# A change to a kernel

A Trainium2 kernel in raw Bass. Each change is traced through the code before it is run; then its result is given, and at the end why.

## The inputs

From the reference program:

~~~python
D_MODEL = 1024
BATCH = 1
SEQ = 512
DEPTH = 1
PLE_DIM = 256
D_MIX = D_MODEL
W_GRP = D_MIX // 4
N_HEADS_GRP = 4
HEAD_DIM = W_GRP // N_HEADS_GRP
GMLP_CHUNK = 128
RGLRU_CONV = 4
RGLRU_C = 8.0
HGRN_CHUNK = 64
POOL_WINDOWS = (2, 4, 8, 16)
D_FF = 2816
FFN_CONV = 3
EPS = 1e-6
COLS_A = 2 * W_GRP
COLS_B = 2 * W_GRP
COLS_C = 4 * W_GRP
COLS_D = W_GRP
OFF_B = COLS_A
OFF_C = OFF_B + COLS_B
OFF_D = OFF_C + COLS_C
D_PROJ = OFF_D + COLS_D
DEPTH_2 = 2
HEAD_DIM_2 = 64
ATTN_Q_HEADS = 8
ATTN_KV_HEADS = 2
ATTN_GROUP = ATTN_Q_HEADS // ATTN_KV_HEADS
ATTN_WIDTH = ATTN_Q_HEADS * HEAD_DIM_2
ATTN_KV_WIDTH = ATTN_KV_HEADS * HEAD_DIM_2
WINDOW = 128
ATTN_BLOCK = 128
RWKV_HEADS = 8
RWKV_WIDTH = RWKV_HEADS * HEAD_DIM_2
DECAY_LORA = 64
ICLR_LORA = 64
GATE_LORA = 128
RWKV_SIZES = (RWKV_WIDTH, RWKV_WIDTH, RWKV_WIDTH, DECAY_LORA, ICLR_LORA, GATE_LORA)
RWKV_COLS = sum(RWKV_SIZES)
RWKV_LN_EPS = 64e-5
RET_HEADS = 8
RET_WIDTH = RET_HEADS * HEAD_DIM_2
RET_CHUNK = 128
def setup_inputs(seed=0):
    out = dict(first_inputs(seed))
    for name, value in second_inputs(seed + 1).items():
        if name != "x":
            out[name + "_2"] = value
    return out
def setup_inputs(seed=0):
    import zlib
    import numpy as np
    out = dict(_drawn_inputs(seed))
    spreads = {}
    factors = {'a_ln_g': 8.0,
     'a_ln_b': 7.787,
     'b_ba': 8.0,
     'b_bx': 8.0,
     'c_norm_g': 5.286,
     'norm2_g': 2.71,
     'norm3_g': 26.327,
     'attn_q_norm_g_2': 8.0,
     'attn_k_norm_g_2': 8.0,
     'attn_sinks_2': 147.906,
     'rwkv_w2_2': 8.0,
     'rwkv_a0_2': 3.614,
     'rwkv_k_k_2': 7.183,
     'rwkv_k_a_2': 5.912,
     'rwkv_lnx_g_2': 6.065,
     'rwkv_lnx_b_2': 5.984,
     'norm2_g_2': 2.706}
    for name, (base, spread) in spreads.items():
        noise = np.random.default_rng([zlib.crc32(name.encode()), seed]).standard_normal(out[name].shape)
        drawn = base * np.exp(spread * noise) if base else spread * noise
        out[name] = jnp.asarray(drawn.astype(out[name].dtype))
    for name, factor in factors.items():
        out[name] = (out[name] * factor).astype(out[name].dtype)
    return out
~~~

## The kernel

This version passes the check below. Parts that the changes do not touch are left out, as marked.

~~~python
from contextlib import ExitStack
import numpy as np
import concourse.bass as bass
from concourse import mybir
F32, F32R, U32 = mybir.dt.float32, mybir.dt.float32r, mybir.dt.uint32
ACT, ALU = mybir.ActivationFunctionType, mybir.AluOpType
AX = mybir.AxisListType
P = 128
T = 512
NT = T // P
D = 1024
DC = D // P
LAYERS = 2
HD = 64
CH = 64
FFC = 2816 // P
PARTS = (8, 8, 6)
EPS = 1e-6
LN_EPS = 64e-5
DECAY = float(np.exp(-0.5))
B1_IN, X_OUT, O_PAIRS, PE_PAIRS = 9, 4, 24, 8
FFN_PAIRS = sum(PARTS) + X_OUT * len(PARTS)
B1_PAIRS = B1_IN + 2 * X_OUT + FFN_PAIRS + PE_PAIRS
RW_PAIRS, RET_PAIRS, AT_PAIRS = 7, 8, 3
LAYER_PAIRS = RW_PAIRS + RET_PAIRS + AT_PAIRS + O_PAIRS + X_OUT + FFN_PAIRS
G_N1, G_N2, G_N3, G_FIN, G_L = 0, 1, 2, 3, 4
V_MU, V_W0, V_A0, V_KK, V_KA, V_RK, V_LNG, V_LNB, V_GQ, V_GK, V_SINK = 0, 14, 18, 22, 26, 30, 34, 38, 42, 43, 44
V_N = 52
U_CW, U_CB, U_BA, U_BX, U_LAM, U_CN, U_DS, U_FW, U_FB = 0, 8, 10, 12, 14, 16, 18, 20, 20 + 3 * 2 * FFC
U_N = U_FB + 2 * FFC
def shape_constants():
# ... lines 32 to 37 left out
    c["eps"] = np.tile(np.array([EPS, LN_EPS]), (P, 1))
# ... lines 39 to 62 left out
    c["reset64"] = np.tile((t % CH != 0) * 1.0, (P, 1))
    c["reset128"] = np.tile((t % P != 0) * 1.0, (P, 1))
# ... lines 65 to 72 left out
KEEP = [("ident", (P,)), ("headones", (P,)), ("ones", (P,)), ("eps", (2,)), ("gains", (9, DC)), ("vec2", (V_N,))]
FIRST = [("hgmask", (8, P)), ("reset128", (T,)), ("invcnt", (2, T)), ("causal", (P,)), ("vec1", (U_N,)),
         ("wa", (2, P)), ("wx", (2, P)), ("dw", (2, P)), ("ws", (4, P)), ("lng", (2 * P,)), ("lnb", (2 * P,)),
         ("bs", (2, P))]
RWKV = [("w2", (4, P)), ("a2", (4, P)), ("g2", (4, P)), ("rwmask", (2 * CH,)), ("lev", (6, CH)),
        ("ident64", (CH,)), ("reset64", (T,))]
RETAT = [("swap", (P,)), ("cos", (T,)), ("sin", (T,)), ("xi", (4, P)), ("dmat", (2, 4, P)), ("zeta", (8,)), ("cdecay", (4,)),
         ("atmask", (NT, 2 * P))]
def build(nc, dram, out):
    ctx = ExitStack()
    with ctx:
        at = [16512]
        def place(name, shape, dt=F32, offset=None):
            n = 4 * int(np.prod(shape))
            if offset is None:
                offset = at[0]
                at[0] += (n + 31) // 32 * 32
            return nc.alloc_sbuf_tensor_at(name, [P, *shape], dt, offset=offset), offset
# ... lines 91 to 99 left out
        K = {}
# ... lines 101 to 112 left out
        KH_LEV, KV_LEV = 2, 4
        def states(n):
            return z[:, 8 + n // 2, (n % 2) * 2 * P:(n % 2 + 1) * 2 * P]
# ... lines 116 to 131 left out
        y1_lo, _ = place("y1_lo", (4, T), F32R, offset=rw_at + C4)
        z_at, _ = place("z_at", (6, T), offset=rw_at + 2 * C4)
        y2_hi, _ = place("y2_hi", (4, T), F32R, offset=rt_at)
        y2_lo, _ = place("y2_lo", (4, T), F32R, offset=rt_at + C4)
# ... lines 136 to 170 left out
        an = {}
# ... lines 172 to 181 left out
        acc = [ctx.enter_context(nc.psum_tensor(f"acc{s}", [P, T], F32)) for s in range(2)]
        bank = [ctx.enter_context(nc.psum_tensor(f"bank{s}", [P, T], F32)) for s in range(6)]
        def sem(name):
            return ctx.enter_context(nc.semaphore(name))
# ... lines 186 to 203 left out
        s2 = {n: sem("rw_" + n) for n in (
            "z", "lora_in", "wa", "sig", "kks", "L", "exp", "nrm_in", "nrm", "rn", "root", "kh", "ops", "tr", "tok",
            "sc", "scev", "g1", "tl", "y", "yi", "g", "xt", "gev", "w", "wev", "au", "auev", "tq", "tev", "qev", "dd", "y0", "st",
            "yo", "gd", "ysq", "yvar", "yroot", "gate", "done")}
        s3 = {n: sem("rt_" + n) for n in (
            "z", "sw", "vT", "rot", "sc", "st", "ktr", "kz", "vt", "o", "rev", "osb", "osum", "root", "silu", "done")}
        s4 = {n: sem("an_" + n) for n in (
            "sq", "ss", "root", "kn", "kc", "sc", "mx", "p", "pn", "pT", "pTe", "o", "done")}
        o_gate, o_sig = sem("o_gate"), sem("o_sig")
        load_wait = 16
        def bc(ap, n):
            return ap.unsqueeze(2).to_broadcast([ap.shape[0], ap.shape[1], n])
        def mid(ap, n):
            return ap.unsqueeze(1).to_broadcast([ap.shape[0], n, ap.shape[1]])
        def r3(ap, k):
            return ap.rearrange("p (a b) -> p a b", a=k)
        def bits(ap):
            return ap.bitcast(F32)
        def tile_of(t, a, k, n):
            return t[:, a:a + k, bass.ts(n, P)]
        block = ctx.enter_context(nc.Block())
        @block.sync
        def _(sp):
            def load(pairs, names, I0, index=None, from_pair=0):
                def one(i):
                    for s in range(2):
                        src = dram[names[s]] if index is None else dram[names[s]][index]
                        n = src.shape[-1]
                        sp.wait_ge(w_split[s], I0 + i + 1)
                        sp.sem_inc(pe_turn, 1)
                        sp.dma_start(raw[:, s, 0:n], src[i + from_pair, s] if len(src.shape) == 4 else src[i + from_pair]).then_inc(raw_in[s], 16)
                with sp.Fori(0, pairs) as i:
                    one(i)
            for name, _ in KEEP[:-1]:
                sp.dma_start(K[name][:], dram[name]).then_inc(keep_in, 16)
            I = 0
# ... lines 240 to 254 left out
            with sp.Fori(0, LAYERS) as l:
                I = B1_PAIRS + l * LAYER_PAIRS
# ... lines 257 to 259 left out
                for n, name in ((RW_PAIRS, "w2_rw"), (RET_PAIRS, "w2_ret"), (AT_PAIRS, "w2_at")):
                    load(n, (name, name), I, l); I = I + n
                sp.wait_ge(s2["done"], l * NT + NT)
                sp.sem_inc(pe_turn, 1)
                for name, _ in RETAT:
# ... lines 265 to 275 left out
        def _(pool):
            for s in range(2):
                pool.sem_inc(w_split[s], 1)
            def high_part(s, I, n):
                pool.wait_ge(raw_in[s], 16 * (I + 1))
                pool.wait_ge(hi_done[s], I + 1)
                pool.sem_inc(pool_turn, 1)
                nc.gpsimd.tensor_scalar(w_hi[:, s, 0:n], raw[:, s, 0:n], 1.0, 0.0, ALU.mult, ALU.add).then_inc(w_half[s], 1)
            def low_part(s, I, n):
                pool.wait_ge(slot_done[s], I + 1)
                pool.sem_inc(pool_turn, 1)
                pool.drain()
                nc.gpsimd.tensor_tensor(w_lo[:, s, 0:n], raw[:, s, 0:n], bits(w_hi[:, s, 0:n]),
                                        ALU.subtract).then_inc(w_split[s], 1)
            def split_pair(widths, I):
                for s in range(2):
                    high_part(s, I, widths[s] * P)
                    low_part(s, I, widths[s] * P)
            def split(pairs, widths, I0):
                with pool.Fori(0, pairs) as i:
                    split_pair(widths, I0 + i)
            def ffn_split(I):
                for n in PARTS:
                    split(n, (DC, DC), I); I = I + n
                    split(X_OUT, (n, n), I); I = I + X_OUT
                return I
# ... lines 302 to 318 left out
            A, B = (z[:, s:s + 3, :].rearrange("p (s t) c -> p s (t c)", s=1)[:, 0, 0:2 * (T + 16)].rearrange("p (j c) -> p j c", j=2)
# ... lines 320 to 323 left out
            def kept(dst, src):
                nc.gpsimd.tensor_scalar(dst, src, 1.0, 0.0, ALU.mult, ALU.add)
            def double(dst, src, w, rows, j):
                tt(dst[rows, j, 16:16 + T], src[rows, j, 16:16 + T], src[rows, j, 16 - w:16 - w + T], ALU.add)
# ... lines 328 to 354 left out
            I = ffn_split(B1_IN + 2 * X_OUT)
            split(PE_PAIRS, (DC, 2), I)
            with pool.Fori(0, LAYERS) as l:
                I = B1_PAIRS + l * LAYER_PAIRS
# ... lines 359 to 390 left out
        def _(pe):
# ... lines 392 to 394 left out
            def mm(o, a, b, first, last, shared=False):
                return nc.tensor.matmul(o, a, b, start=first, stop=last, skip_group_check=shared)
# ... lines 397 to 429 left out
            def normed(pairs, I, count, stat):
                late(0, I, xg, full, xg_ready, count)
                stats(stat)
                slot(1, I, xg, full)
                slots(pairs - 1, I + 1, xg, full)
            def three(s, a, k, first, last):
                w = slice(k * P, (k + 1) * P)
                mm(acc[s][:], w_hi[:, s, w], a[0][:, k, :], first, False)
                hi_pass = mm(acc[s][:], w_hi[:, s, w], a[1][:, k, :], False, False)
                return hi_pass, mm(acc[s][:], w_lo[:, s, w], a[0][:, k, :], False, last)
# ... lines 440 to 462 left out
            def slots(pairs, I0, a, chunks):
                with pe.Fori(0, pairs) as i:
                    for s in range(2):
                        slot(s, I0 + i, a, chunks)
# ... lines 467 to 469 left out
            def stats(count):
                pe.wait_ge(sumsq_ready, count)
                pe.sem_inc(pe_turn, 1)
                mm(bank[5][:], K["ones"][:], sumsq[:], True, True).then_inc(stat_ready, 1)
            def feed_forward(I, hid0, xg0, stat, ahead=0):
                for k, n in enumerate(PARTS):
                    if k == 0:
                        normed(n, I, xg0, stat)
                    else:
                        slots(n, I, xg, full)
                    I = I + n
                    hid_slots(I, n, hid0 + sum(PARTS[:k]), ahead and ahead - n); I = I + X_OUT
                return I
            def head_sums(o, v):
                return mm(o, K["headones"][:], v, True, True)
# ... lines 485 to 488 left out
            def pair(i):
                for s in range(2):
                    slot(s, i, xg, full)
            def transposed(b, src):
                for n in range(NT):
                    for c in range(2):
                        last = nc.tensor.transpose(bank[b + n // 2][:, (2 * (n % 2) + c) * P:(2 * (n % 2) + c + 1) * P],
                                                   src[:, c, n * P:(n + 1) * P], K["ident"][:])
                last.then_inc(s1["vT"], 1)
# ... lines 498 to 594 left out
            I = feed_forward(B1_IN + 2 * X_OUT, 0, DC, 2, 10)
# ... lines 596 to 602 left out
            with pe.Fori(0, LAYERS) as l:
                I = B1_PAIRS + l * LAYER_PAIRS
                def after(name, j, k, per):
                    pe.wait_ge(s2[name], l * 4 * per + j * per + k)
                    pe.sem_inc(pe_turn, 1)
# ... lines 608 to 626 left out
                def chunk(n, c):
                    return slice(n * P + c * CH, n * P + (c + 1) * CH)
                def col(n):
                    return slice(n * CH, (n + 1) * CH)
                def other(p, c):
                    return half[c if p == 0 else 1 - c]
                def lora(j):
                    mm(bank[0][:], K["w2"][:, j, :], z_rw[:, 12, :], True, True)
                    mm(bank[5][:], K["a2"][:, j, :], z_rw[:, 12, :], True, True).then_inc(s2["wa"], 1)
                def sums(j, k):
                    if k == 3:
                        after("kks", j, 1, 1)
                        after("nrm_in", j, 1, 1)
                    to, frm, at = bank[k // 2], rw[("sq", "bon")[k // 2]], slice(k % 2 * 2 * P, (k % 2 + 1) * 2 * P)
                    last = head_sums(to[:, at], frm[:, at])
                    if k == 0:
                        last.then_inc(s2["nrm"], 1)
                def variance(j):
                    after("ysq", j, 1, 1)
                    head_sums(bank[3][:], rw["Lr"][:]).then_inc(s2["yvar"], 1)
                    mm(bank[2][:], K["g2"][:, j, :], z_rw[:, 13, :], True, True).then_inc(s2["gate"], 1)
                def rwkv_pair(j):
                    F = I + 2 * j
                    G, X, Y, AU, AW, SCB, SCK = (rw[k] for k in ("G", "X", "Y", "AU", "AW", "SCB", "SCK"))
                    passes = 0
                    def fill(k):
                        nonlocal passes
                        while k:
                            s, lo = passes // 24, passes % 24
                            n = min(k, 24 - lo)
                            part(s % 2, F + s // 2, lo, lo + n)
                            passes, k = passes + n, k - n
# ... lines 659 to 793 left out
                I = I + RW_PAIRS
                for j in range(4):
                    rwkv_pair(j)
                I = I + RET_PAIRS
                def query_sums(i):
                    pe.wait_ge(s4["sq"], AT_PAIRS * l + i + 1)
                    pe.sem_inc(pe_turn, 1)
                    for c in range(2 * i, 2 * i + 2):
                        last = head_sums(bank[c][:], an["sq"][:, c, :])
                    last.then_inc(s4["ss"], 1)
                def key_sums():
                    pe.wait_ge(s4["sq"], AT_PAIRS * l + AT_PAIRS)
                    pe.sem_inc(pe_turn, 1)
                    head_sums(bank[4][:], an["sq"][:, 4, :])
                    for n in range(NT):
                        last = nc.tensor.transpose(bank[5][:, n * P:(n + 1) * P], z_at[:, 5, n * P:(n + 1) * P], K["ident"][:])
                    last.then_inc(s4["ss"], 1)
                slot(0, I, xg, full)
# ... lines 812 to 816 left out
                slot(0, I + 2, xg, full)
                after("done", 3, 1, 1)
                query_sums(1)
                slot(1, I + 2, xg, full)
                I = I + AT_PAIRS
                pe.wait_ge(s4["root"], AT_PAIRS * l + 1)
                pe.sem_inc(pe_turn, 1)
                pe.wait_ge(s2["done"], l * NT + NT)
                pe.sem_inc(pe_turn, 1)
                pe.wait_ge(retat_in, load_wait * len(RETAT) * (l + 1))
                pe.sem_inc(pe_turn, 1)
                O = I
                def after(sems, name, n, k=1, per=1):
                    pe.wait_ge(sems[name], (l * NT + n) * per + k)
                    pe.sem_inc(pe_turn, 1)
                def rotate(n):
                    after(s3, "rev", n)
                    mm(bank[0][:], K["swap"][:], tile_of(z_rt, 0, 4, n), True, True)
                    mm(bank[1][:], K["swap"][:], tile_of(z_rt, 4, 4, n), True, True).then_inc(s3["sw"], 1)
                def values(n):
                    if n == 0:
                        pe.wait_ge(s4["root"], AT_PAIRS * l + AT_PAIRS)
                        pe.sem_inc(pe_turn, 1)
                    for j in range(4):
                        last = nc.tensor.transpose(bank[5][:, j * P:(j + 1) * P], z_rt[:, 12 + j, n * P:(n + 1) * P], K["ident"][:])
                    last.then_inc(s3["vT"], 1)
                def attend(n):
                    after(s4, "kc", n)
                    for j in range(4):
                        for p in range(2):
                            r = slice(p * HD, (p + 1) * HD)
                            last = mm(bank[2 * p + j // 2][:, (j % 2) * 2 * P:(j % 2 + 1) * 2 * P], z_at[r, j, n * P:(n + 1) * P],
                                      an["k"][r, j // 2, n * P:(n + 2) * P], True, True)
                    last.then_inc(s4["sc"], 1)
                rotate(0)
                for n in range(NT):
                    F = O + 2 * n
# ... lines 854 to 863 left out
                            r = slice(p * HD, (p + 1) * HD)
                            mm(bank[2 + p][:, j * P:(j + 1) * P], rt["kr"][r, j, :], rt["qr"][r, j, :], True, True)
                    if n > 0:
                        after(s3, "root", n - 1)
                    for j in range(4):
                        last = nc.tensor.transpose(bank[4][:, j * P:(j + 1) * P], rt["kr"][:, j, :], K["ident"][:])
                    last.then_inc(s3["sc"], 1)
                    slot(1, F, y1, four)
                    after(s3, "kz", n)
                    after(s3, "vt", n)
                    for j in range(4):
                        js = slice(j * P, (j + 1) * P)
                        mm(bank[0][:, js], rt["R"][:, j, :], rt["qx"][:, j, :], j == 0, False, True)
                    for h in range(8):
                        j, p = h // 2, h % 2
                        mm(bank[0][p * HD:(p + 1) * HD, j * P:(j + 1) * P], rt["vt"][:, h * HD:(h + 1) * HD],
                           rt["ST"][:, p, j, :], False, h == 7, True)
                    for j in range(4):
                        js = slice(j * P, (j + 1) * P)
                        last = mm(bank[1][:, js], rt["kz"][:, js], rt["vt"][:, js], True, True)
                    last.then_inc(s3["o"], 1)
                    slot(0, F + 1, xg, full)
                    after(s3, "osb", n)
                    head_sums(bank[4][:], rt["sq"][:].rearrange("p a b -> p (a b)")).then_inc(s3["osum"], 1)
                    if n < NT - 1:
                        rotate(n + 1)
                        values(n + 1)
                    else:
                        after(s3, "rev", NT)
                        attend(0)
                    slot(1, F + 1, y1, four)
                I = O + 2 * NT
                for n in range(NT):
                    F = I + 2 * n
                    slot(0, F, xg, full)
                    if n == 0:
                        pe.wait_ge(s3["done"], l * NT + NT)
                        pe.sem_inc(pe_turn, 1)
                    slot(1, F, y2, four)
                    slot(0, F + 1, xg, full)
                    for p in range(2):
                        after(s4, "pn", n, p + 1, 2)
                        for j in range(4):
                            for b in range(2):
                                last = nc.tensor.transpose(bank[2 * p + j // 2][:, (2 * (j % 2) + b) * P:(2 * (j % 2) + b + 1) * P],
                                                           an["s"][:, p, j, b * P:(b + 1) * P], K["ident"][:])
                        last.then_inc(s4["pT"], 1)
                    slot(1, F + 1, y2, four)
                    after(s4, "pTe", n)
                    if n < NT - 1:
                        attend(n + 1)
                    for h in range(8):
                        j, p = h // 2, h % 2
                        kv = h // 4
                        for b in range(2):
                            last = mm(bank[4][p * HD:(p + 1) * HD, j * P:(j + 1) * P], an["v"][:, b, kv * HD:(kv + 1) * HD],
                                      an["pT"][:, 4 * p + j, b, :], b == 0, b == 1)
                    last.then_inc(s4["o"], 1)
                I = I + 2 * NT
                slot(0, I, xg, full)
                pe.wait_ge(s4["done"], l * NT + NT)
                pe.sem_inc(pe_turn, 1)
                slot(1, I, y1, four)
                with pe.Fori(1, DC) as j:
                    slot(0, I + j, xg, full)
                    slot(1, I + j, y1, four)
                I = I + DC
                hid0 = FFC + l * (DC + FFC)
                hid_slots(I, DC, hid0); I = I + X_OUT
                feed_forward(I, hid0 + DC, DC * (2 * l + 4), 2 * l + 6)
        @block.vector
        def _(dve):
            v = nc.vector
            for s in range(2):
                dve.sem_inc(acc_free[s], 1)
            def tt(o, a, b, op=ALU.mult):
                return v.tensor_tensor(o, a, b, op)
            def done(s, I):
                dve.wait_ge(slot_done[s], I + 2)
            def splitted(hi, lo, src):
                v.tensor_copy(hi, src)
                dve.drain()
                return tt(lo, src, bits(hi), ALU.subtract)
            def gain_of(g, j):
                return K["gains"][:, g, bass.ds(j, 1)]
            def norm_end(count_root):
                dve.drain()
                dve.sem_inc(sumsq_ready, 1)
                dve.wait_ge(root_ready, count_root)
                dve.sem_inc(dve_turn, 1)
            def add_to_x(I0, rounds=None, final=False):
                def low_half(j):
                    dve.wait_ge(hi_ready, rounds + j + 1)
                    tt(sumsq[:], sumsq[:], bank[2 + j % 2][:], ALU.add)
                    tt(xg_lo[:, j, :], bank[j % 2][:], bits(xg_hi[:, j, :]), ALU.subtract).then_inc(xg_ready, 1)
                if rounds is not None:
                    v.memset(sumsq[:], 0.0)
                for j in range(DC):
                    done(j % 2, I0 + j // 2)
                    tt(x[:, j, :], x[:, j, :], acc[j % 2][:], ALU.add).then_inc(acc_free[j % 2], 1)
                    dve.drain()
                    if final:
                        dve.sem_inc(x_final, 1)
# ... lines 967 to 973 left out
            def scaled(s, I, dst):
                done(s, I)
                return tt(dst, acc[s][:], rstd[:])
            def hidden(j, gate, val, h=None):
                h = ffn["h"][:] if h is None else h
                tt(h, gate, val)
                dve.drain()
                splitted(hid_hi[:, j, :], hid_lo[:, j, :], h).then_inc(hid_ready, 1)
# ... lines 982 to 996 left out
            def ms(ap, val=0.0):
                return v.memset(ap, val)
# ... lines 999 to 1013 left out
            def take(i, dst):
                for s in range(2):
                    scaled(s, i, dst[:, s, :]).then_inc(acc_free[s], 1)
                dve.drain()
                dve.sem_inc(s1["z"], 1)
# ... lines 1019 to 1022 left out
            def col(k):
                return vec[:, k:k + 1]
# ... lines 1025 to 1129 left out
            def decays(lev):
                m, e = 1 << lev, m1[("ta", "tf")[lev % 2]]
                for j in range(2):
                    lj = lf[:, j, :].rearrange("p (b m) -> p b m", m=2 * m)
                    tt(e[:, j, :].rearrange("p (b m) -> p b m", m=2 * m), lj, lj[:, :, m - 1:m].to_broadcast([P, T // (2 * m), 2 * m]), ALU.subtract)
                dve.drain()
                dve.sem_inc(s1["ex"], 1)
            def decayed(lev):
                m, e, k = 1 << lev, m1[("ta", "tf")[lev % 2]], lev % 2
                for second, dst, src in ((1, ("tb", "tg")[k], z[:, 6:8, :]), (0, ("tc", "th")[k], m1["te"][:])):
                    o, a, b = m1[dst][:], e[:], src
                    if lev >= 2:
                        o, a, b = (t.rearrange("p j (b s m) -> p (j b) s m", s=2, m=m)[:, :, second, :] for t in (o, a, b))
                    tt(o, a, b)
                dve.drain()
            def chosen(lev):
                for half in range(2):
                    dve.wait_ge(s1["sc"], 2 * lev + half + 1)
                    for p in range(2):
                        v.copy_predicated(att[:, half, p], mid(K["hgmask"][:, lev, :], 4), r3(bank[2 * half + p][:], 4))
                    dve.drain()
                    dve.sem_inc(s1["scev"], 1)
# ... lines 1152 to 1168 left out
            def partial(i):
                for s in range(2):
                    done(s, B1_IN + i)
                    tt(x[:, 2 * i + s, :], x[:, 2 * i + s, :], acc[s][:], ALU.add).then_inc(acc_free[s], 1)
            decays(0)
# ... lines 1174 to 1261 left out
            def embedding_gate(j):
                scaled(0, I + j, ffn["t"][:]).then_inc(acc_free[0], 1)
                dve.drain()
                dve.sem_inc(h_pre, 1)
            def embedding(j):
                dve.wait_ge(h_act, FFC + j + 1)
                done(1, I + j)
                tt(bank[1][:], acc[1][:], ffn["act"][:]).then_inc(acc_free[1], 1)
                dve.drain()
                tt(x[:, j, :], x[:, j, :], bank[1][:], ALU.add)
                dve.drain()
                dve.sem_inc(x_ready, 1)
            def squares(j, count):
                dve.wait_ge(hi_ready, 3 * DC + count)
                tt(sumsq[:], sumsq[:], bank[2 + j % 2][:], ALU.add)
                tt(sumsq_fin, sumsq_fin, bank[4 - 4 * (j % 2)][:], ALU.add)
            def low_half(c, count):
                dve.wait_ge(hi_ready, 3 * DC + count)
                v.scalar_tensor_tensor(xg_lo[:, c, :], x[:, c, :], K["gains"][:, G_L, c:c + 1], bits(xg_hi[:, c, :]),
                                       ALU.mult, ALU.subtract).then_inc(xg_ready, 1)
# ... lines 1282 to 1302 left out
            def pcol(k, n=4):
                return vec2[:, k:k + n]
            with dve.Fori(0, LAYERS) as l:
                I = B1_PAIRS + l * LAYER_PAIRS
# ... lines 1307 to 1312 left out
                def shifted(i, s, j):
                    h, zj = bank[2 + s], z_rw[:, j, :]
                    scaled(s, I + i, h[:]).then_inc(acc_free[s], 1)
                    dve.drain()
                    v.tensor_scalar(zj, h[:], rw["stay"][:, j:j + 1], None, ALU.mult)
                    dve.drain()
                    v.scalar_tensor_tensor(zj[:, 1:T], h[:, 0:T - 1], pcol(V_MU + j, 1), zj[:, 1:T], ALU.mult, ALU.add)
                    dve.drain()
                def after(name, j, k, per):
                    dve.wait_ge(s2[name], l * 4 * per + j * per + k)
                def say(name, k=1):
                    dve.drain()
                    dve.sem_inc(s2[name], k)
                def in_chunks(ap):
                    return ap.rearrange("p (i t) -> p i t", t=CH)
                kk, sq, kp, ra, Lr, Dl, eM, bon = (rw[k][:] for k in ("kk", "sq", "kp", "a", "Lr", "Dl", "eM", "bon"))
                A_, R_ = rw["AR"][:, :, 0, :], rw["AR"][:, :, 1, :]
# ... lines 1330 to 1351 left out
                def gated(j):
                    zk = z_rw[:, 4 + j, :]
                    after("yroot", j, 1, 1)
                    dve.sem_inc(dve_turn, 1)
                    v.scalar_tensor_tensor(zk, zk, pcol(V_LNG + j, 1), Lr, ALU.mult, ALU.mult)
                    dve.drain()
                    v.scalar_tensor_tensor(zk, zk, pcol(V_LNB + j, 1), z_rw[:, j, :], ALU.add, ALU.add)
                    dve.drain()
                    after("gate", j, 1, 1)
                    tt(zk, zk, bank[2][:])
                    say("gd")
                def high(j):
                    v.tensor_copy(y1_hi[:, j, :], z_rw[:, 4 + j, :])
                    dve.drain()
                def low(j):
                    tt(y1_lo[:, j, :], z_rw[:, 4 + j, :], bits(y1_hi[:, j, :]), ALU.subtract)
                    say("done")
                def norms(j):
                    after("nrm", j, 1, 1)
                    dve.sem_inc(dve_turn, 1)
                    v.tensor_scalar(bank[0][:], bank[0][:], 1e-24, None, ALU.max)
                    say("rn")
                def rwkv_pair(j):
                    F = I + 2 * j
                    def take(s, k):
                        scaled(s, F + k, z_rt[:, 4 * j + 2 * k + s, :]).then_inc(acc_free[s], 1)
                    def key_scores(p):
                        tt(rw["SCK"][:, p].rearrange("p n s t -> p n (s t)"), r3(bank[(5, 0)[p]][:], NT), mid(K["rwmask"][:], NT))
                        say("scev")
# ... lines 1381 to 1453 left out
                    v.tensor_copy(rw["S"][:, 1, :], bank[2][:, 0:HD])
# ... lines 1455 to 1464 left out
                        v.scalar_tensor_tensor(rw["S"][:, i + 1, :], rw["S"][:, i, :], rw["pc"][:, n, c:c + 1],
                                               bank[2 + c][:, n * HD:(n + 1) * HD], ALU.mult, ALU.add)
# ... lines 1467 to 1486 left out
                I = I + RW_PAIRS
                for j in range(4):
                    rwkv_pair(j)
                I = I + RET_PAIRS
                ms(an["k"][:, :, 0:P])
                def normalise_queries(i):
                    dve.wait_ge(s4["root"], AT_PAIRS * l + i + 1)
                    for c in (2 * i, 2 * i + 1):
                        v.scalar_tensor_tensor(z_at[:, c, :], z_at[:, c, :], pcol(V_GQ, 1), an["rs"][:, c, :], ALU.mult, ALU.mult)
                for i in range(AT_PAIRS):
                    for s in range(2):
                        scaled(s, I + i, z_at[:, 2 * i + s, :]).then_inc(acc_free[s], 1)
                    if i == 0:
                        gated(3)
# ... lines 1501 to 1503 left out
                    for c in (2 * i, 2 * i + 1):
                        if c < 5:
                            tt(an["sq"][:, c, :], z_at[:, c, :], z_at[:, c, :])
                    dve.drain()
                    dve.sem_inc(s4["sq"], 1)
                    if i > 0:
                        normalise_queries(i - 1)
                I = I + AT_PAIRS
                def gate(i, first):
                    scaled(0, first + i, ffn["t"][:]).then_inc(acc_free[0], 1)
                    dve.drain()
                    dve.sem_inc(o_gate, 1)
                def branch(i, first, dst):
                    dve.wait_ge(o_sig, l * O_PAIRS + i + 1)
                    done(1, first + i)
                    tt(dst, acc[1][:], ffn["act"][:]).then_inc(acc_free[1], 1)
                    dve.drain()
                O = I
# ... lines 1522 to 1525 left out
                def after(sems, name, n, k=1, per=1):
                    dve.wait_ge(sems[name], (l * NT + n) * per + k)
                def say(sems, name):
                    dve.drain()
                    dve.sem_inc(sems[name], 1)
# ... lines 1531 to 1546 left out
                for n in range(NT):
# ... lines 1548 to 1554 left out
                    for kv in (1, 0):
                        r, at_n = slice(kv * HD, (kv + 1) * HD), slice(n * P + P, n * P + 2 * P)
                        v.scalar_tensor_tensor(an["k"][r, kv, at_n], z_at[r, 4, n * P:(n + 1) * P], vec2[r, V_GK:V_GK + 1],
                                               an["k"][r, 0, at_n], ALU.mult, ALU.mult)
                    dve.drain()
# ... lines 1560 to 1565 left out
                    tt(rt["sq"][:], rt["o"][:], rt["o"][:])
                    say(s3, "osb")
                    for p in range(2):
                        r = slice(p * HD, (p + 1) * HD)
                        tt(rt["R"][r, :, r], rt["R"][r, :, r], r3(bank[1][r, :], 4)[:, :, r], ALU.add)
                    say(s3, "rev")
                    gate(2 * n + 1, O)
                    if n < NT - 1:
                        rotated(n + 1)
                    after(s3, "root", n)
                    tt(rt["o"][:], rt["o"][:], rt["sq"][:])
                    dve.drain()
                    after(s3, "silu", n)
                    tt(rt["o"][:], rt["o"][:], rt["gs"][:])
                    dve.drain()
                    splitted(tile_of(y2_hi, 0, 4, n), tile_of(y2_lo, 0, 4, n), rt["o"][:])
                    branch(2 * n + 1, O, mixed[:, 2 * n + 1, :])
                    say(s3, "done")
                ms(an["v"][:])
                dve.drain()
                def attended(n):
                    after(s4, "o", n)
                    v.tensor_copy(an["o"][:], r3(bank[4][:], 4))
                    dve.drain()
                    splitted(tile_of(y1_hi, 0, 4, n), tile_of(y1_lo, 0, 4, n), an["o"][:])
                    say(s4, "done")
                for n in range(NT):
                    def add_branch(k):
                        j = 2 * n + k
                        branch(DC + j, O, ffn["sq"][:])
                        tt(mixed[:, j, :], mixed[:, j, :], ffn["sq"][:], ALU.add)
                        dve.drain()
                    mask = K["atmask"][:, n, :]
                    after(s4, "sc", n)
                    for p in range(2):
                        hs = slice(4 * p, 4 * p + 4)
                        for b in range(2):
                            v.scalar_tensor_tensor(an["s"][:, p, 2 * b:2 * b + 2, :], r3(bank[2 * p + b][:], 2), HD ** -0.5, mid(mask, 2),
                                                   ALU.mult, ALU.add)
                        dve.drain()
                        v.tensor_reduce(an["mx"][:, hs], an["s"][:, p], AX.X, ALU.max)
                        dve.drain()
                        tt(an["mx"][:, hs], an["mx"][:, hs], pcol(V_SINK + 4 * p, 4), ALU.max)
                        dve.drain()
                        v.tensor_scalar(an["nm"][:, hs], an["mx"][:, hs], -1.0, None, ALU.mult)
                        tt(an["es"][:, hs], pcol(V_SINK + 4 * p, 4), an["mx"][:, hs], ALU.subtract)
                        say(s4, "mx")
                        if n == 0 and p == 0:
                            gate(DC, O)
                    if n > 0:
                        gate(DC + 2 * n, O)
                        after(s4, "o", n - 1)
                    v.tensor_copy(an["v"][:, 0, :], an["v"][:, 1, :])
                    dve.drain()
                    v.tensor_copy(an["v"][:, 1, :], z_at[:, 5, n * P:(n + 1) * P])
                    for p in range(2):
                        hs = slice(4 * p, 4 * p + 4)
                        after(s4, "p", n, p + 1, 2)
                        tt(an["sum"][:, hs], an["sum"][:, hs], an["es"][:, hs], ALU.add)
                        dve.drain()
                        v.reciprocal(an["sum"][:, hs], an["sum"][:, hs])
                        dve.drain()
                        tt(an["s"][:, p], an["s"][:, p], bc(an["sum"][:, hs], 2 * P))
                        say(s4, "pn")
                    if n > 0:
                        attended(n - 1)
                    add_branch(0)
                    gate(DC + 2 * n + 1, O)
                    add_branch(1)
                attended(NT - 1)
                with dve.Fori(0, DC) as j:
                    gate(2 * DC + j, O)
                    branch(2 * DC + j, O, ffn["h"][:])
                    tt(ffn["h"][:], ffn["h"][:], mixed[:, j, :], ALU.add)
                    dve.drain()
                    splitted(hid_hi[:, j, :], hid_lo[:, j, :], ffn["h"][:]).then_inc(hid_ready, 1)
                I = I + O_PAIRS
                dve.drain()
                add_to_x(I, 5 * DC + 2 * DC * l); I = I + X_OUT
                norm_end(2 * l + 6)
                swiglu(I, FFC + PE_PAIRS + l * FFC, 6 * DC + 2 * DC * l)
                ms(rstd_fin, 1.0)
                dve.drain()
                dve.sem_inc(sumsq_ready, 1)
        @block.scalar
        def _(act):
            def fn(o, i, f, **kw):
                return nc.scalar.activation(o, i, f, **kw)
            def rsqrt(o, sums, n, eps=None):
                if eps is None:
                    fn(o, sums, ACT.Ln)
                else:
                    fn(o, sums, ACT.Ln, scale=1.0 / n, bias=K["eps"][:, eps:eps + 1])
                act.drain()
                return fn(o, o, ACT.Exp, scale=-0.5)
            LOG_EXP, EXP_TANH, SIGMOID, SILU, GELU, SQRT = (
                "natural_log_exp_and_others", "exp_and_others", "sigmoid_and_others", "silu_and_others",
                "gelu_apprx_tanh_and_others", "sqrt_and_others")
            def table(name):
                nc.scalar.preload_act_table_set(name)
            def roots(count, load=True):
                if load:
                    table(LOG_EXP)
                act.wait_ge(stat_ready, count)
                act.sem_inc(act_turn, 1)
                rsqrt(rstd[:], bank[5][:], D, 0).then_inc(root_ready, 1)
            def high_halves(added, gain):
                table(LOG_EXP)
                for j in range(DC):
                    act.wait_ge(x_ready, added + j + 1)
                    act.sem_inc(act_turn, 1)
                    g = K["gains"][:, gain, j:j + 1]
                    fn(bank[j % 2][:], x[:, j, :], ACT.Identity, scale=g)
                    fn(xg_hi[:, j, :], x[:, j, :], ACT.Identity, scale=g)
                    fn(bank[2 + j % 2][:], x[:, j, :], ACT.Square).then_inc(hi_ready, 1)
            def gates(n, pre0, f, name, src="t"):
                table(name)
                with act.Fori(0, n) as i:
                    act.wait_ge(h_pre, pre0 + i + 1)
                    act.sem_inc(act_turn, 1)
                    fn(ffn["act"][:], ffn["t"][:] if src == "t" else bank[0][:], f).then_inc(h_act, 1)
# ... lines 1687 to 1745 left out
            for lev in range(7):
# ... lines 1747 to 1751 left out
                if lev == 0:
                    act.wait_ge(s1["vT"], 2)
                    for b in range(2):
                        last = fn(z[:, 16 + b, :], bank[4 + b][:], ACT.Copy)
                    last.then_inc(s1["iev"], 1)
                if lev == 1:
# ... lines 1758 to 1763 left out
                if lev == KH_LEV + 1:
                    act.wait_ge(s1["khT"], 1)
                    for n in range(NT - 1):
                        last = fn(states(n), bank[4 + n // 2][:, (n % 2) * 2 * P:(n % 2 + 1) * 2 * P], ACT.Copy)
                    last.then_inc(s1["khv"], 1)
            for lev in (5, 6):
# ... lines 1770 to 1772 left out
                for half in range(2):
                    act.wait_ge(s1["sc"], 2 * lev + half + 1)
                    for p in range(2):
                        for r in range(0, P, 2 * m):
                            last = fn(att[r:r + m, half, p, :, r + m:r + 2 * m], r3(bank[2 * half + p][r:r + m, :], 4)[:, :, r + m:r + 2 * m], ACT.Copy)
                    last.then_inc(s1["sca"], 1)
            table(SILU)
# ... lines 1780 to 1793 left out
            def finished(j):
                act.wait_ge(x_ready, 2 * DC + j + 1)
                fn(bank[2 + j % 2][:], x[:, j, :], ACT.Square)
                fn(bank[4 - 4 * (j % 2)][:], x[:, j, :], ACT.Square, scale=K["gains"][:, G_FIN, j:j + 1])
                fn(x[:, j, :], x[:, j, :], ACT.Identity, scale=K["gains"][:, G_FIN, j:j + 1]).then_inc(hi_ready, 1)
            def high_half(c):
                fn(xg_hi[:, c, :], x[:, c, :], ACT.Identity, scale=K["gains"][:, G_L, c:c + 1]).then_inc(hi_ready, 1)
# ... lines 1801 to 1816 left out
            with act.Fori(0, LAYERS) as l:
# ... lines 1818 to 1824 left out
                def after(name, j, k, per):
                    act.wait_ge(s2[name], l * 4 * per + j * per + k)
                    act.sem_inc(act_turn, 1)
                def vcol(k):
                    return vec2[:, k:k + 1]
                def sigmoids(j):
                    after("wa", j, 1, 1)
                    fn(rw["eM"][:], bank[0][:], ACT.Sigmoid, bias=vcol(V_W0 + j))
                    fn(rw["a"][:], bank[5][:], ACT.Sigmoid, bias=vcol(V_A0 + j)).then_inc(s2["sig"], 1)
                def keys(j):
                    fn(rw["kk"][:], z_rw[:, 4 + j, :], ACT.Identity, scale=vcol(V_KK + j))
                    fn(rw["sq"][:], z_rw[:, 4 + j, :], ACT.Square, scale=vcol(V_KK + j)).then_inc(s2["kks"], 1)
                def exponentials(j):
                    after("L", j, 1, 1)
                    fn(rw["AR"][:, :, 0, :], r3(rw["eM"][:], NT), ACT.Exp, scale=-DECAY)
                    act.drain()
                    fn(rw["eM"][:], rw["Lr"][:], ACT.Exp, scale=DECAY)
                def to_end(j):
                    for i in range(8):
                        at = slice(i * CH, (i + 1) * CH)
                        fn(rw["Dl"][:, at], rw["Lr"][:, at], ACT.Exp, scale=DECAY, bias=rw["end"][:, i:i + 1])
                def swapped(p, src):
                    G = rw["G"][:, p].rearrange("p n t -> p (n t)")
                    if p == 0:
                        last = fn(G, src, ACT.Copy)
                    else:
                        for c in range(2):
                            last = fn(G[(1 - c) * HD:(2 - c) * HD, :], src[c * HD:(c + 1) * HD, :], ACT.Copy)
                    last.then_inc(s2["gev"], 1)
                def read_out(j):
                    after("yo", j, 1, 1)
                    y = z_rw[:, 4 + j, :].rearrange("p (n c t) -> p n c t", n=NT, c=2)
                    for c in range(2):
                        fn(y[:, :, c, :], r3(bank[4 + c][:, 0:T // 2], NT), ACT.Copy)
                def spread(j):
                    act.drain()
                    fn(rw["Lr"][:], z_rw[:, 4 + j, :], ACT.Square).then_inc(s2["ysq"], 1)
                    after("yvar", j, 1, 1)
                    rsqrt(rw["Lr"][:], bank[3][:], HD, 1).then_inc(s2["yroot"], 1)
                def rwkv_pair(j):
# ... lines 1865 to 1871 left out
                    after("tr", j, 1, 2)
                    fn(rw["tokV"][:].rearrange("p n e -> p (n e)"), bank[0][:], ACT.Copy)
                    fn(rw["tokK"][:].rearrange("p n e -> p (n e)"), bank[5][:], ACT.Copy).then_inc(s2["tok"], 1)
                    after("tr", j, 2, 2)
                    fn(rw["AW"][:, :, 0, 0, :], r3(bank[2][:], NT)[:, :, 0:HD], ACT.Copy)
                    for c in range(2):
                        fn(rw["AW"][(1 - c) * HD:(2 - c) * HD, :, 1, 0, :], r3(bank[2][c * HD:(c + 1) * HD, :], NT)[:, :, HD:P], ACT.Copy)
                    for p in range(2):
                        last = fn(rw["SCB"][:, p, :, 2, :], r3(bank[1][:], NT)[:, :, p * HD:(p + 1) * HD], ACT.Copy)
                    last.then_inc(s2["tok"], 1)
                    after("g1", j, 1, 1)
# ... lines 1883 to 1885 left out
                    for lev in range(1, 6):
# ... lines 1887 to 1894 left out
                        if lev == 2:
                            after("w", j, 1, 1)
                            for p in range(2):
                                last = fn(rw["AW"][:, :, p, 1, :], r3(bank[(5, 0)[p]][:, 0:T // 2], NT), ACT.Copy)
                            last.then_inc(s2["wev"], 1)
                        elif lev == 3 and j < 3:
                            table(LOG_EXP)
                    after("au", j, 1, 1)
                    fn(rw["AU"][:, 0].rearrange("p n s t -> p (n s t)"), bank[0][:], ACT.Copy).then_inc(s2["auev"], 1)
                    after("tq", j, 1, 1)
                    for c in range(2):
                        last = fn(rw["T"][:, :, c, :], r3(bank[c][:], NT)[:, :, HD:P], ACT.Copy)
                    last.then_inc(s2["tev"], 1)
                    if j < 3:
# ... lines 1909 to 1922 left out
                def gate_sigmoid(i):
                    act.wait_ge(o_gate, l * O_PAIRS + i + 1)
                    act.sem_inc(act_turn, 1)
                    fn(ffn["act"][:], ffn["t"][:], ACT.Sigmoid).then_inc(o_sig, 1)
                def root_of(count, pairs):
                    act.wait_ge(s4["ss"], AT_PAIRS * l + count)
                    act.sem_inc(act_turn, 1)
                    for o, b in pairs:
                        fn(o, bank[b][:], ACT.Ln, scale=1.0 / HD, bias=K["eps"][:, 0:1])
                    act.drain()
                    for o, b in pairs:
                        last = fn(o, o, ACT.Exp, scale=-0.5)
                    return last
                for i in range(2):
                    root_of(i + 1, [(an["rs"][:, c, :], c) for c in (2 * i, 2 * i + 1)]).then_inc(s4["root"], 1)
                root_of(3, [(an["k"][:, 0, P:], 4)])
                fn(z_at[:, 5, :], bank[5][:], ACT.Copy).then_inc(s4["root"], 1)
                table(SILU)
                act.wait_ge(s3["z"], l + 1)
                act.sem_inc(act_turn, 1)
                def after(sems, name, n, k=1, per=1):
                    act.wait_ge(sems[name], (l * NT + n) * per + k)
                    act.sem_inc(act_turn, 1)
                for n in range(NT):
                    after(s3, "vT", n)
                    fn(rt["vt"][:], bank[5][:], ACT.Copy).then_inc(s3["vt"], 1)
                    if n > 0:
                        after(s3, "done", n - 1)
                    fn(rt["gs"][:], tile_of(z_rt, 8, 4, n), ACT.Silu).then_inc(s3["silu"], 1)
                    table(SIGMOID)
                    gate_sigmoid(2 * n)
                    table(LOG_EXP)
                    after(s3, "osum", n)
                    rsqrt(rt["sq"][:], r3(bank[4][:], 4), HD, 0).then_inc(s3["root"], 1)
                    table(SIGMOID)
                    after(s4, "kn", n)
                    for kv in range(2):
                        r, q, at_n = slice(kv * HD, (kv + 1) * HD), slice((1 - kv) * HD, (2 - kv) * HD), slice(n * P + P, n * P + 2 * P)
                        last = fn(an["k"][q, kv, at_n], an["k"][r, kv, at_n], ACT.Copy)
                    last.then_inc(s4["kc"], 1)
                    gate_sigmoid(2 * n + 1)
                    table(SILU)
                table(EXP_TANH)
                act.drain()
                for n in range(NT):
                    for p in range(2):
                        after(s4, "mx", n, p + 1, 2)
                        fn(an["es"][:, 4 * p:4 * p + 4], an["es"][:, 4 * p:4 * p + 4], ACT.Exp)
                        for h in range(4 * p, 4 * p + 4):
                            s1h = an["s"][:, p, h % 4, :]
                            fn(s1h, s1h, ACT.Exp, bias=an["nm"][:, h:h + 1], accum_out=an["sum"][:, h:h + 1])
                        act.drain()
                        act.sem_inc(s4["p"], 1)
                    table(SIGMOID)
                    gate_sigmoid(DC + 2 * n)
                    for p in range(2):
                        after(s4, "pT", n, p + 1, 2)
                        for b in (2 * p, 2 * p + 1):
                            last = fn(an["pT"][:, 2 * b:2 * b + 2].rearrange("p a b c -> p (a b c)"), bank[b][:], ACT.Copy)
                    last.then_inc(s4["pTe"], 1)
                    gate_sigmoid(DC + 2 * n + 1)
                    table(EXP_TANH)
                table(SIGMOID)
                with act.Fori(0, DC) as i:
                    gate_sigmoid(2 * DC + i)
                high_halves(3 * DC + 2 * DC * l, G_L + 1 + 2 * l)
                roots(2 * l + 6, False)
                gates(FFC, FFC + PE_PAIRS + l * FFC, ACT.Silu, SILU)
                high_halves(4 * DC + 2 * DC * l, G_L + 2 + 2 * l)
def slots(w, order=None):
    k, n = w.shape[0] // P, w.shape[1] // P
    s = w.reshape(k, P, n, P).transpose(2, 1, 0, 3)
    if order is not None:
        s = s[np.asarray(order)]
    return np.ascontiguousarray(s).reshape(-1, 2, P, k * P)
def columns(v):
    return np.ascontiguousarray(v.reshape(-1, P).T)
def per_head(v):
    return np.concatenate([v, v]).reshape(P, 1)
def block_diagonal(w):
    o = np.zeros((P, 2, P), w.dtype)
    for h in range(4):
        p = slice((h % 2) * HD, (h % 2 + 1) * HD)
        o[p, h // 2, p] = w[h]
    return o
def lay_out(a):
    d = dict(shape_constants())
    x, f = a["x"][0], {k: v[0] for k, v in a.items() if not k.endswith("_2") and k not in ("x", "final_g")}
    d["x"] = np.ascontiguousarray(x.T).reshape(DC, P, T)
    d["p"] = np.ascontiguousarray(f["p"][0].T.reshape(2, P, T).transpose(1, 0, 2))
    g = [f["norm1_g"], f["norm2_g"], f["norm3_g"], a["final_g"]]
    for l in range(LAYERS):
        g += [a["norm1_g_2"][l], a["norm2_g_2"][l]]
    g.append(a["norm1_g_2"][0])
    d["gains"] = np.ascontiguousarray(np.stack([columns(v) for v in g], 1))
    d["w1_in"] = slots(f["w_in"], [4, 5, 6, 7, 2, 3, 0, 1, 10, 11, 8, 9, 12, 13, 14, 15, 16, 17])
    for k in range(2):
        d[f"w1_out{k}"] = slots(f["w_out"][k * 4 * P:(k + 1) * 4 * P])
    both = [c for j in range(FFC) for c in (j, FFC + j)]
    def ffn(name, up, down):
        pairs, at = slots(up, both), 0
        for k, n in enumerate(PARTS):
            d[f"{name}_up{k}"] = np.ascontiguousarray(pairs[at:at + n])
            d[f"{name}_down{k}"] = slots(down[at * P:(at + n) * P])
            at += n
# ... lines 2028 to 2041 left out
    def keep(name, v):
        per_layer.setdefault(name, []).append(v)
# ... lines 2044 to 2046 left out
        def take(order):
            return s[np.asarray(order)].reshape(-1, 2, P, DC * P)
# ... lines 2049 to 2072 left out
def kernel(**inputs):
    import concourse.bacc as bacc
    from concourse.bass_utils import run_bass_kernel_spmd
    nc = bacc.Bacc("TRN2", target_bir_lowering=False, num_devices=1)
    arrays, dram = {}, {}
    for name, v in lay_out({k: np.asarray(v) for k, v in inputs.items()}).items():
        arrays["in_" + name] = v
        dram[name] = nc.dram_tensor("in_" + name, v.shape, mybir.dt.from_np(v.dtype), kind="ExternalInput").ap()
    out = nc.dram_tensor("out_x", (DC, P, T), F32, kind="ExternalOutput").ap()
    build(nc, dram, out)
    r = run_bass_kernel_spmd(nc, [arrays], core_ids=[0])
    return np.ascontiguousarray(r.results[0]["out_x"].reshape(D, T).T).reshape(1, T, D)
~~~

## The check

Each version is built for the chip and then run in the instruction-level simulator with its race detector on. The run must end, and the outputs must be finite and agree with the reference within bounds. A version can fail by a data race, a semaphore race, a deadlock, NaN or inf, wrong values, a read of memory that it has not written, or a refusal by the build. The simulator fills memory that was never written with NaN and refuses most reads of bytes that still belong to an earlier tile.

## Change 1, to the kernel above

~~~diff
--- before.py
+++ after.py
@@ -912,6 +912,8 @@
                     after(s4, "pTe", n)
                     if n < NT - 1:
                         attend(n + 1)
+                    if n > 0:
+                        after(s4, "done", n - 1)
                     for h in range(8):
                         j, p = h // 2, h % 2
                         kv = h // 4
@@ -1614,10 +1616,6 @@
                             gate(DC, O)
                     if n > 0:
                         gate(DC + 2 * n, O)
-                        after(s4, "o", n - 1)
-                    v.tensor_copy(an["v"][:, 0, :], an["v"][:, 1, :])
-                    dve.drain()
-                    v.tensor_copy(an["v"][:, 1, :], z_at[:, 5, n * P:(n + 1) * P])
                     for p in range(2):
                         hs = slice(4 * p, 4 * p + 4)
                         after(s4, "p", n, p + 1, 2)
@@ -1627,9 +1625,9 @@
                         dve.drain()
                         tt(an["s"][:, p], an["s"][:, p], bc(an["sum"][:, hs], 2 * P))
                         say(s4, "pn")
+                    add_branch(0)
                     if n > 0:
                         attended(n - 1)
-                    add_branch(0)
                     gate(DC + 2 * n + 1, O)
                     add_branch(1)
                 attended(NT - 1)
@@ -1973,6 +1971,12 @@
                             fn(s1h, s1h, ACT.Exp, bias=an["nm"][:, h:h + 1], accum_out=an["sum"][:, h:h + 1])
                         act.drain()
                         act.sem_inc(s4["p"], 1)
+                        if p == 0:
+                            if n > 0:
+                                after(s4, "o", n - 1)
+                            fn(an["v"][:, 0, :], an["v"][:, 1, :], ACT.Copy)
+                            act.drain()
+                            fn(an["v"][:, 1, :], z_at[:, 5, n * P:(n + 1) * P], ACT.Copy)
                     table(SIGMOID)
                     gate_sigmoid(DC + 2 * n)
                     for p in range(2):
~~~

### Trace

1. The hunks, in order.
 - PE: before the o(n) matmuls into `bank[4]`, for n > 0, `after(s4, "done", n - 1)`.
 - DVE: removes the wait on `s4["o"]` and both copies into `an["v"]`.
 - DVE: `add_branch(0)` moves ahead of `attended(n - 1)`.
 - ACT: inside `p == 0`, after `act.sem_inc(s4["p"], 1)`, a wait on `s4["o"]` (n > 0), Copy v1 to v0, drain, Copy of `z_at[:, 5, ...]` into v1.

2. Does PE's new wait name the right count? `after` waits `(l * NT + n - 1) + 1`. In layer 0 that is 1, 2, 3 for n = 1, 2, 3; in layer 1 it is 5, 6, 7. `attended(k)` raises `done` to l*4+k+1, so value l*4+n means that `attended(n - 1)` has ended, through `say`'s drain. DVE is the only printed producer. The count fits.

3. Why does the moved `add_branch(0)` matter? Its `branch` increments `acc_free[1]`, which `slot(1, F + 1, y2, four)` presumably takes (`slot` is left out). Formerly that increment followed the read `v.tensor_copy(an["o"][:], r3(bank[4][:], 4))`; now it precedes it. Can o(n) overwrite bank 4 under that read, or collide with it in the bank? For n = 1, `attended(0)` reads bank 4, drains and raises done to 1; PE waits for 1 before the matmuls. The same holds at n = 2 (2) and n = 3 (3). `attended(3)` follows the loop and PE waits `l * NT + NT` before the y1 slots. At n = 0 of layer 1, layer 0's done = 4 was already awaited. No overlap remains on bank 4.

4. Can the new waits close a cycle? Trip n = 1: PE ends trip 0 with `attend(1)` (sc = 2), then o(0), with no done wait.
 - DVE takes sc, says mx twice, runs `gate(DC + 2)`, which needs slot(0, F), issued after o(0).
 - ACT at p = 0 increments p, then waits o >= 1, which PE reached without anything from trip 1. It then does p = 1 and `gate_sigmoid(DC + 2)`.
 - DVE normalises, says pn twice, and `add_branch(0)` needs that sigmoid and slot(1, F), both before PE's new wait. `attended(0)` needs only o = 1, giving done = 1.
 - PE transposes after pn, ACT copies pT and raises pTe, PE runs `attend(2)`, waits done = 1 (already reachable), runs o(1).
 ACT's `gate_sigmoid(DC + 3)` waits for a gate after `attended(0)`, and stands after pTe, so it holds nothing that o(1) needs. At n = 3, ACT waits o = 3; o(2) waits done = 2, given by `attended(1)` in DVE's trip 2, which needs only o(1). Every edge points backwards in time. At n = 0 neither new wait is issued.

5. Who writes `an["v"]` before ACT's first read? `ms(an["v"][:])` and `dve.drain()` precede the first `say(s4, "mx")`, which ACT awaits with `after(s4, "mx", n, p + 1, 2)`. Layer 1's memset follows layer 0's `attended(3)`, which awaited o(3), and o(3) awaited pTe, which lies behind ACT's last v copy. Zeroes are present at n = 0.

6. Same-engine hazards on ACT. The read of v1 at trip n follows `act.drain()` just above it, so trip n-1's write has landed. The drain between the two copies orders the read of v1 before its overwrite. `z_at[:, 5, :]` was written by ACT from bank 5 earlier, and `act.drain()` stands before the n loop. The Trainium skill page on VectorE warns that a same-engine read straight after a write can be stale; these drains cover each case.

7. Does PE see v? o(n) waits `pTe`; after the v copies, trip p = 1 executes `act.drain()`, then the pT copies carry the increment. So v is complete. Against overwriting: ACT waits o(n-1) = l*4+n, attached to the last matmul that reads v, and matmuls complete in program order by the TensorE page. Closed in both directions.

8. What else hung on the removed DVE wait? `an["s"]` is rewritten only after sc(n), which PE raises after pTe(n-1); `attended` still has its own o wait. `ffn["act"]` is read in `add_branch(0)` before `gate(DC + 2n + 1)` releases the next sigmoid. `ffn["sq"]` and `mixed` stay on DVE with drains. `z_at` in layer 1 is rewritten after o(3) of layer 0, hence after ACT's last read.

9. Legality: ACT may read and write SBUF, the shapes match the old copies, and the ScalarE page puts copy in every table set, so EXP_TANH serves. The declaration of `an["v"]` is left out, but the name and slices are unchanged.

10. No fault is found. The riskiest access is o(n)'s write of bank 4 after the reorder, closed by `after(s4, "done", n - 1)`. The forecast is a pass.

Verdict before the run: it passes the check (chance of passing: 93 in 100).

### Result

The version passed the check.

## Why change 1 passed

A near version failed with a data race:

~~~text
PsumBankConflict: PSUM bank conflict (core 0): PE WRITE(bank4) and the earlier DVE READ(bank4) both use PSUM bank 6, partitions 0-31, and nothing orders them: the earlier instruction is DVE instruction #1036 and engine PE is only synchronized with DVE instructions through #1034.
Prior Instruction I-11240 : DVE TensorCopy wait:S[an_o]>=R[DVE_tmp_9863] out=[dt.float32@an_o_163_set:[[512, 128], [1, 512]]] in=[dt.float32@bank4_set:[[512, 128], [1, 512]]] 
[cut]
~~~

From that version to this one:

~~~diff
--- before.py
+++ after.py
@@ -913,4 +913,6 @@
                     if n < NT - 1:
                         attend(n + 1)
+                    if n > 0:
+                        after(s4, "done", n - 1)
                     for h in range(8):
                         j, p = h // 2, h % 2
~~~

The easiest place to break was `bank[4]`. DVE reads it in `v.tensor_copy(an["o"][:], r3(bank[4][:], 4))`, and PE rewrites it in the next trip's `an["v"]` matmuls. With `add_branch(0)` moved ahead of `attended(n - 1)`, the `acc_free[1]` increment and the pn signals that PE takes before o(n) all come before that read (pn did so already), so none of them shows that it has ended.

The near version lacks only `after(s4, "done", n - 1)` on PE. Its run stopped on exactly this pair: a PE WRITE of bank4 against the earlier DVE TensorCopy, which itself waits on `an_o`, with PE synchronized only through DVE #1034 while the read is #1036. That DVE has a semaphore event two instructions earlier fits the moved branch; that identification is likely, since the ids of other instructions are not printed.

With the line, PE waits for `l * NT + n`, which `say(s4, "done")` reaches after a drain that follows the copy. The wait closes no cycle: `attended(n - 1)` itself waits only for o(n-1), issued a trip earlier, and what DVE runs before it needs only work that PE issues before the new wait.

The rule is in the message, and the PSUM page states it too: two engines must not touch one bank and quadrant unordered.

On a chip. No chip run of this version is shown, and a pass in the simulator leaves that open.

The trace in hindsight. The forecast was right. Step 3 decided it: it saw that the `acc_free[1]` increment now precedes the bank 4 read and tied the order to the done wait. Step 2's counts hold: 1, 2, 3 in layer 0 and 5, 6, 7 in layer 1. Step 4's order of waits closes without a cycle. The result settles the doubts about deadlock and about the `an["v"]` copies on ACT for the simulator only. Step 3 rested partly on `slot`, which is left out, as it said.

To carry over. When a consumer's read of a PSUM bank is moved behind a signal that the bank's next writer used to rely on, check that the writer waits on a signal raised after that read.
